# A change to a kernel

A Trainium2 kernel in Tile for eight cores. Each change is traced through the code before it is run; then its result is given, and at the end why.

## The inputs

From the reference program:

~~~python
D_MODEL = 1024
BATCH = 1
SEQ = 2048
DEPTH = 1
D_MIX = D_MODEL
D_CONV = D_MIX // 2
CONV_KERNEL = 31
D_GLA_V = D_MIX - D_CONV
D_GLA_K = D_GLA_V // 2
GLA_HEADS = 4
HEAD_K = D_GLA_K // GLA_HEADS
HEAD_V = D_GLA_V // GLA_HEADS
GATE_RANK = 16
GATE_TAU = 16.0
CHUNK = 64
D_FF = ((8 * D_MODEL + 3 * 256 - 1) // (3 * 256)) * 256
D_IN = 2 * D_CONV + 2 * D_GLA_K + 2 * D_GLA_V + GATE_RANK
EPS = 1e-6
kernel_name = "hybrid_conv_gla_adaln_block"
_drawn_inputs = setup_float32
def setup_float32(seed: int = 0) -> dict:
    key = jax.random.key(0)
    ks = jax.random.split(key, 20)
    f32 = jnp.float32
    def nrm(k, shape, scale):
        return jax.random.normal(k, shape, f32) * scale
    return {
        "x": nrm(ks[0], (BATCH, SEQ, D_MODEL), 1.0),
        "c": nrm(ks[1], (BATCH, D_MODEL), 1.0),
        "w_ada": nrm(ks[2], (DEPTH, D_MODEL, 6 * D_MODEL), D_MODEL ** -0.5),
        "b_ada": nrm(ks[3], (DEPTH, 6 * D_MODEL), 0.02),
        "g_mix": 1.0 + nrm(ks[4], (DEPTH, D_MODEL), 0.02),
        "w_in": nrm(ks[5], (DEPTH, D_MODEL, D_IN), D_MODEL ** -0.5),
        "conv_w": nrm(ks[6], (DEPTH, CONV_KERNEL, D_CONV), CONV_KERNEL ** -0.5),
        "conv_b": nrm(ks[7], (DEPTH, D_CONV), 0.02),
        "ln_g": 1.0 + nrm(ks[8], (DEPTH, D_CONV), 0.02),
        "ln_b": nrm(ks[9], (DEPTH, D_CONV), 0.02),
        "w_a2": nrm(ks[10], (DEPTH, GATE_RANK, D_GLA_K), GATE_RANK ** -0.5),
        "b_a2": nrm(ks[11], (DEPTH, D_GLA_K), 0.02),
        "gla_norm_g": 1.0 + nrm(ks[12], (DEPTH, HEAD_V), 0.02),
        "w_out": nrm(ks[13], (DEPTH, D_MIX, D_MODEL), D_MIX ** -0.5),
        "g_ffn": 1.0 + nrm(ks[14], (DEPTH, D_MODEL), 0.02),
        "w_ffn_in": nrm(ks[15], (DEPTH, D_MODEL, 2 * D_FF), D_MODEL ** -0.5),
        "w_ffn_out": nrm(ks[16], (DEPTH, D_FF, D_MODEL), D_FF ** -0.5),
        "w_ada_final": nrm(ks[17], (D_MODEL, 2 * D_MODEL), D_MODEL ** -0.5),
        "b_ada_final": nrm(ks[18], (2 * D_MODEL,), 0.02),
        "g_final": 1.0 + nrm(ks[19], (D_MODEL,), 0.02),
    }
def setup_float32(seed=0):
    import zlib
    import numpy as np
    out = dict(_drawn_inputs(seed))
    spreads = {}
    factors = {'g_mix': 4.868,
     'conv_b': 48.919,
     'ln_g': 64.0,
     'ln_b': 64.0,
     'b_a2': 8.0,
     'gla_norm_g': 8.0,
     'g_ffn': 15.584,
     'g_final': 9.499,
     'b_ada_final': 3.147}
    for name, (base, spread) in spreads.items():
        noise = np.random.default_rng([zlib.crc32(name.encode()), seed]).standard_normal(out[name].shape)
        drawn = base * np.exp(spread * noise) if base else spread * noise
        out[name] = __import__('jax').numpy.asarray(drawn.astype(out[name].dtype))
    for name, factor in factors.items():
        out[name] = (out[name] * factor).astype(out[name].dtype)
    return out
def setup_inputs():
    return {k: jnp.asarray(v).astype(jnp.bfloat16) for k, v in setup_float32(0).items()}
~~~

## The kernel

This version passes the check below.

~~~python
import math
import ml_dtypes
import numpy as np
from concourse import bass, mybir
from concourse.libnrt import PhysicalAddress
from concourse.replica_groups import get_dma_mask_from_physical, logical_to_physical_core_id
F32 = mybir.dt.float32
BF = mybir.dt.bfloat16
I32 = mybir.dt.int32
ACT = mybir.ActivationFunctionType
ALU = mybir.AluOpType
ENG = mybir.EngineType
NR = 8
TOK = 256
D = 1024
KC = 8
HALO = 32
W = TOK + HALO
UW = W + 2
ZW = TOK + 28
DFF = 2816
NF = DFF // 128
EPS = 1e-6
O_CV, O_CG, O_Q, O_K, O_V, O_OG, O_A = 0, 512, 1024, 1280, 1536, 2048, 2560
CLAMP = 40.0 * 16.0
CORES = ("core_a", "core_b", "hbm")
SPLIT = 4
def input_shard_spec():
    return {
        "c": (None, CORES),
        "w_ada": (None, CORES, None),
        "w_ada_final": (CORES, None),
    }
def kernel(tc, ins, outs):
    nc = tc.nc
    G = [list(range(NR))]
    out = outs[0]
    cb_np = np.zeros((128, 128 + 128 + 32 + 516), dtype=np.float32)
    cb_np[:, 0:128] = np.eye(128)
    cb_np[:, 128:256] = np.triu(np.ones((128, 128)))
    cb_np[:, 256:288] = np.tile(np.eye(32), (4, 1))
    for p in range(36):
        cb_np[p, 288 + p % 4] = 1.0
        cb_np[p, 292 + 128 * (p % 4): 292 + 128 * (p % 4) + 128] = 1.0
    cb_d = nc.inline_tensor(cb_np.astype(ml_dtypes.bfloat16), name="cb_c")
    rank_np = np.zeros((NR, 128, 16), dtype=np.float32)
    for r in range(NR):
        rank_np[r, :, :r] = 1.0
        rank_np[r, :, 8] = 1.0 if r else 0.0
        for p in range(128):
            if p < 32:
                rank_np[r, p, 12 + p % 4] = 1.0
    rank_d = nc.inline_tensor(rank_np, name="rank_c")
    V, S, P, PE, SP = nc.vector, nc.scalar, nc.gpsimd, nc.tensor, nc.sync
    def after(ins, dep):
        tc.add_manual_dep(ins.ins, dep.ins.name, mybir.DependencyInfo(mybir.DependencyClass.Sync, mybir.DependencyReason.DATA), reason="pace")
    def T(pool, shape, dt, name, **kw):
        return pool.tile(list(shape), dt, name=name, tag=kw.pop("tag", name), **kw)
    with (
        tc.sbuf_pool(name="cst", bufs=1) as cst,
        tc.sbuf_pool(name="wgt", bufs=1) as wgt,
        tc.psum_pool(name="ps", bufs=1) as ps,
        tc.manual_schedule(engines={ENG.PE, ENG.Activation, ENG.DVE, ENG.SP, ENG.Pool}),
    ):
        def PS(shape, dt, tag, name):
            bufs = {"mm": 4, "tp": 2, "oo": 2}[tag]
            return ps.tile(list(shape), dt, name=name, tag=tag, bufs=bufs)
        def rsq(o, v, add, n):
            P.tensor_scalar(v, v, add, None, ALU.add)
            P.tensor_tensor(o, v, mhalf[:, 0:n], ALU.pow)
        bulk = []
        def load(o, i, deep=3, dep=None):
            d = SP.dma_start(out=o, in_=i)
            if dep is not None:
                after(d, dep)
            if len(bulk) >= deep:
                after(d, bulk[-deep])
            bulk.append(d)
        base_cm = tc.sbuf_pool(name="base", bufs=1)
        base = base_cm.__enter__()
        win = T(base, [128, KC, 2576], BF, "win")
        wada = [T(base, [128, 2048], BF, "wada%d" % i, tag="wada", bufs=3) for i in range(3)]
        cwz = T(base, [128, 16, 8], BF, "cwz")
        dgz = T(base, [128, 16, 8, 32], BF, "dgz")
        hT = T(base, [128, KC, W], BF, "hT")
        wa2 = T(base, [16, 256], BF, "wa2")
        gnb = T(base, [128, 128], BF, "gnb")
        evB = [T(cst, [36, 512], BF, "evB%d" % i) for i in range(3)]
        front_cm = tc.sbuf_pool(name="front", bufs=1)
        front = front_cm.__enter__()
        cstb = T(cst, [128, 804], BF, "cstb")
        ident, maskb, id32, sel4, selr = cstb[:, 0:128], cstb[:, 128:256], cstb[:, 256:288], cstb[0:36, 288:292], cstb[0:36, 292:804]
        ccol = T(cst, [128, 1], BF, "ccol")
        S.dma_start(out=ccol[:], in_=ins["c"][0, :].unsqueeze(1))
        SP.dma_start(out=wada[0][:], in_=ins["w_ada"][0, :, 0:2048])
        pid = nc.sync.partition_id()
        xt = T(cst, [128, 2, D], BF, "xt")
        xh = T(front, [HALO, D], BF, "xh")
        xr = ins["x"][0, bass.ds(pid * TOK, TOK), :].rearrange("(b p) d -> p b d", p=128)
        SP.dma_start(out=xt[:, 0, :], in_=xr[:, 0, :])
        SP.dma_start(out=xh[:], in_=ins["x"][0, bass.ds((pid * TOK + (2048 - HALO)) % 2048, HALO), :])
        SP.dma_start(out=xt[:, 1, :], in_=xr[:, 1, :])
        prm = T(front, [26, 128], BF, "prm")
        cwr = T(front, [128, 128], BF, "cwr")
        mhalf = T(cst, [128, 8], F32, "mhalf")
        P.memset(mhalf[:], -0.5)
        P.memset(cwr[:], 0.0)
        S.dma_start(out=cstb[:], in_=cb_d[:, :])
        S.dma_start(out=prm[2:18, :], in_=ins["b_ada"][0, 0:2048].rearrange("(a b) -> a b", b=128))
        cf = T(cst, [128, 1], F32, "cf")
        S.activation(cf[:], ccol[:], ACT.Silu)
        S.dma_start(out=prm[18:26, :], in_=ins["g_mix"][0, :].rearrange("(a b) -> a b", b=128))
        wv = ins["w_in"][0, :, :].rearrange("(k p) n -> p k n", p=128)
        def load_in(c0, c1, k0=0, k1=KC, dep=None):
            load(win[:, k0:k1, c0:c1], wv[:, k0:k1, c0:c1], dep=dep)
        load_in(O_A, O_A + 16)
        SP.dma_start(out=wa2[:], in_=ins["w_a2"][0, :, :])
        SP.dma_start(out=prm[0:2, :], in_=ins["b_a2"][0, :].rearrange("(a b) -> a b", b=128))
        rk = T(cst, [128, 16], F32, "rk")
        onesf = T(cst, [128, 256], F32, "onesf")
        V.memset(onesf[:], 1.0)
        ss = T(cst, [128, 3], F32, "ss")
        V.memset(ss[:], 1.0)
        onesm = T(cst, [128, 128], BF, "onesm")
        V.memset(onesm[:], 1.0 / 512.0)
        cact = T(cst, [128, 32], BF, "cact")
        V.tensor_copy(cact[:], cf[:].to_broadcast([128, 32]))
        def mod_partial(w, name, dt, pool):
            p = PS([128, 512], F32, "mm", "pm_" + name)
            for j in range(4):
                PE.matmul(p[32 * j: 32 * j + 32, :], lhsT=cact[:], rhs=w[:, 512 * j: 512 * j + 512], start=True, stop=True, tile_position=(0, 32 * j))
            sb = T(pool, [128, 512], dt, "sm_" + name)
            return p, sb
        junk = T(front, [128, D], BF, "junk")
        junk2 = T(front, [128, D], BF, "junk2")
        rs = T(cst, [128, 3], F32, "rs")
        def x_stats():
            S.activation(junk[0:HALO, :], xh[:], ACT.Square, accum_out=ss[0:HALO, 1:2])
            S.activation(junk[:], xt[:, 1, :], ACT.Square, accum_out=ss[:, 2:3])
            V.tensor_tensor_reduce(junk2[:], xt[:, 0, :], xt[:, 0, :], 1.0, 0.0, ALU.mult, ALU.add, ss[:, 0:1])
            rsq(rs[:, 0:2], ss[:, 0:2], D * EPS, 2)
            rsq(rs[:, 2:3], ss[:, 2:3], D * EPS, 1)
        evA = T(front, [32, 512], BF, "evA")
        pmA, smA = mod_partial(wada[0], "A", BF, front)
        S.copy(smA[:, 0:256], pmA[:, 0:256])
        smA_done = V.tensor_copy(smA[:, 256:512], pmA[:, 256:512])
        load_in(O_K, O_K + 256, dep=smA_done)
        load_in(O_V, O_V + 512, 0, 4)
        load_in(O_V, O_V + 512, 4, 8)
        with tc.collective(replica_groups=G, shared_outs=[evA[:]], sems=1) as cc:
            inc = cc.remote_dma_broadcast_einops(evA[:], smA[0:128:32, :], remote_sem=cc.sems[0], repeat="R p f -> S (R p) f")
            x_stats()
            cc.wait_inc(cc.sems[0], inc, acquire=[evA[:]])
        xn = T(front, [128, 2, D], BF, "xn")
        xnh = T(front, [HALO, D], BF, "xnh")
        V.tensor_scalar(xn[:, 0, :], xt[:, 0, :], rs[:, 0:1], None, ALU.mult)
        V.tensor_scalar(xnh[:], xh[:], rs[0:HALO, 1:2], None, ALU.mult)
        prmT = T(cst, [128, 26], F32, "prmT")
        prm2T = T(cst, [128, 20], F32, "prm2T")
        cbT, lgT, lbT = (prm2T[:, a:a + 4] for a in (8, 12, 16))
        ba2T = prmT[:, 0:2]
        g32 = T(cst, [128, 16], F32, "g32")
        nb2 = T(cst, [128, 2], F32, "nb2")
        xT = [PS([128, 3, W], BF, "oo", "xT0"), PS([128, 3, W], BF, "oo", "xT1"), PS([128, 2, W], BF, "tp", "xT2")]
        def warm_up(n):
            p = PS([128, 512], F32, "mm", "pwarm")
            for _ in range(n):
                PE.matmul(p[:], lhsT=onesm[:], rhs=wada[0][:, 0:512], start=True, stop=True)
        def x_transpose(b):
            for k in range(KC):
                PE.transpose(xT[k // 3][:, k % 3, HALO + 128 * b: HALO + 128 * b + 128], xn[:, b, 128 * k: 128 * k + 128], ident)
        warm_up(4)
        pr0 = PS([128, 64], BF, "mm", "pr0")
        PE.transpose(pr0[:, 0:26], prm[:], ident[0:26, 0:26])
        V.tensor_copy(prmT[:], pr0[:, 0:26])
        V.tensor_scalar(g32[:, 0:8], prmT[:, 18:26], 32.0, None, ALU.mult)
        V.tensor_scalar(nb2[:], ba2T, -1.0, None, ALU.mult)
        mA = PS([128, 4, 4], F32, "mm", "mA")
        for cc_ in range(4):
            PE.matmul(mA[:, cc_, :], lhsT=evA[:, 128 * cc_: 128 * cc_ + 128], rhs=sel4[0:32, :], start=True, stop=True)
        warm_up(3)
        x_transpose(0)
        for k in range(KC):
            PE.transpose(xT[k // 3][:, k % 3, 0:HALO], xnh[:, 128 * k: 128 * k + 128], ident[0:HALO, 0:HALO])
        V.tensor_scalar(xn[:, 1, :], xt[:, 1, :], rs[:, 2:3], None, ALU.mult)
        x_transpose(1)
        mAs = T(cst, [128, 4, 4], F32, "mAs")
        V.tensor_tensor(mAs[:], mA[:].rearrange("p c j -> p j c"), prmT[:, 2:18].rearrange("p (j c) -> p j c", c=4), ALU.add)
        sh1 = mAs[:, 0:2, :].rearrange("p j c -> p (j c)")
        A1 = T(cst, [128, 8], F32, "A1")
        V.scalar_tensor_tensor(A1[:], mAs[:, 2:4, :].rearrange("p j c -> p (j c)"), 1.0, g32[:, 0:8], ALU.add, ALU.mult)
        for k in range(KC):
            src = xT[k // 3][:, k % 3, :]
            if k not in (1, 3, 6):
                V.tensor_scalar(hT[:, k, :], src, A1[:, k:k + 1], sh1[:, k:k + 1], ALU.mult, ALU.add)
            else:
                S.activation(hT[:, k, :], src, ACT.Identity, bias=sh1[:, k:k + 1], scale=A1[:, k:k + 1])
        front_cm.__exit__(None, None, None)
        mid_cm = tc.sbuf_pool(name="mid", bufs=1)
        mid = mid_cm.__enter__()
        load_in(O_Q, O_Q + 256)
        load(wada[1][:], ins["w_ada"][0, :, 2048:4096])
        load(wada[2][:], ins["w_ada"][0, :, 4096:6144])
        wada.append(T(base, [128, 2048], BF, "wada3", tag="wada", bufs=3))
        load(wada[3][:], ins["w_ada_final"][:, :])
        prm2 = T(mid, [20, 128], BF, "prm2")
        cwr = T(mid, [128, 128], BF, "cwr2")
        P.memset(cwr[:], 0.0)
        SP.dma_start(out=cwr[0:124, :], in_=ins["conv_w"][0, :, :].rearrange("k (b c) -> (k b) c", c=128))
        SP.dma_start(out=prm2[0:8, :], in_=ins["g_ffn"][0, :].rearrange("(a b) -> a b", b=128))
        SP.dma_start(out=prm2[8:12, :], in_=ins["conv_b"][0, :].rearrange("(a b) -> a b", b=128))
        SP.dma_start(out=prm2[12:16, :], in_=ins["ln_g"][0, :].rearrange("(a b) -> a b", b=128))
        SP.dma_start(out=prm2[16:20, :], in_=ins["ln_b"][0, :].rearrange("(a b) -> a b", b=128))
        SP.dma_start(out=rk[:], in_=rank_d[bass.ds(pid, 1), :, :].rearrange("o p f -> p (o f)"))
        for h in range(2):
            load_in(O_CG + 256 * h, O_CG + 256 * h + 256)
            load_in(O_CV + 256 * h, O_CV + 256 * h + 256)
        for i in range(3):
            src = ins["b_ada_final"][:] if i == 2 else ins["b_ada"][0, 2048 * (i + 1): 2048 * (i + 2)]
            SP.dma_start(out=evB[i][32:36, :], in_=src.rearrange("(a b) -> a b", b=512))
        SP.dma_start(out=gnb[:], in_=ins["gla_norm_g"][0, :].partition_broadcast(128))
        load_in(O_OG, O_OG + 512, 0, 4)
        load_in(O_OG, O_OG + 512, 4, 8)
        gfb = T(cst, [128, D], BF, "gfb")
        wout = T(wgt, [128, KC, D], BF, "wout")
        wov = ins["w_out"][0, :, :].rearrange("(k p) n -> p k n", p=128)
        wfi = ins["w_ffn_in"][0, :, :].rearrange("(k p) n -> p k n", p=128)
        wg, wu = [], []
        def load_ffn(g, pool=wgt, tag="", bufs=3):
            a = T(pool, [128, KC, 256], BF, "wg%d" % g, tag="wg" + tag, bufs=bufs)
            b = T(pool, [128, KC, 256], BF, "wu%d" % g, tag="wu" + tag, bufs=bufs)
            load(a[:], wfi[:, :, g * 256: g * 256 + 256])
            load(b[:], wfi[:, :, DFF + g * 256: DFF + g * 256 + 256])
            wg.append(a)
            wu.append(b)
        def proj_T(col, m, n0, name):
            p = PS([128, W - n0], F32, "mm", name)
            for k in range(KC):
                PE.matmul(p[0:m, :], lhsT=win[:, k, col: col + m], rhs=hT[:, k, n0:], start=k == 0, stop=k == KC - 1)
            return p
        evG = T(mid, [128, NR, 260], BF, "evG")
        ccm = tc.collective(replica_groups=G, shared_outs=[evG[:]] + [e[0:32, :] for e in evB], sems=2)
        cc = ccm.__enter__()
        pa = proj_T(O_A, 16, HALO, "pa")
        aT = T(mid, [16, TOK], BF, "aT")
        S.copy(aT[:], pa[0:16, :])
        qs = T(mid, [128, 4, 128], BF, "qs")
        ks = T(mid, [128, 4, 128], BF, "ks")
        for hp in range(2):
            p = proj_T(O_K + 128 * hp, 128, HALO, "pk")
            V.tensor_copy(ks[:, 2 * hp: 2 * hp + 2, :], p[:].rearrange("p (b t) -> p b t", b=2))
        zp = PS([128, 2, TOK], F32, "mm", "zp")
        for hp in range(2):
            PE.matmul(zp[:, hp, :], lhsT=wa2[:, 128 * hp: 128 * hp + 128], rhs=aT[:], start=True, stop=True)
        sp_ = T(mid, [128, 2, TOK], F32, "sp_")
        C = T(mid, [128, 4, 128], F32, "C")
        for hp in range(2):
            S.activation(sp_[:, hp, :], zp[:, hp, :], ACT.Softplus, bias=nb2[:, hp:hp + 1], scale=-1.0)
            V.tensor_tensor_scan(C[:, 2 * hp: 2 * hp + 2, :].rearrange("p a t -> p (a t)"), onesf[:], sp_[:, hp, :], 0.0, ALU.mult, ALU.add)
        warm = T(mid, [128, 1], F32, "warm")
        S.activation(warm[:], nb2[:, 0:1], ACT.Exp, scale=0.0)
        C4 = C[:].rearrange("p a (i t) -> p (a i) t", t=32)
        Cend = C[:].rearrange("p (h b) t -> p h b t", b=2)[:, :, :, 127]
        dU = T(mid, [128, 4, 128], F32, "dU", tag="f2", bufs=2)
        V.tensor_tensor(dU[:], C[:], C[:, :, 127:128].to_broadcast([128, 4, 128]), ALU.subtract)
        vv = T(mid, [128, 2, 512], BF, "vv")
        def proj_v(b):
            p = PS([128, 512], F32, "mm", "pv")
            for k in range(KC):
                PE.matmul(p[:], lhsT=hT[:, k, HALO + 128 * b: HALO + 128 * b + 128], rhs=win[:, k, O_V: O_V + 512], start=k == 0, stop=k == KC - 1)
            S.copy(vv[:, b, :], p[:])
        def proj_q(hp):
            p = proj_T(O_Q + 128 * hp, 128, HALO, "pq")
            S.activation(qs[:, 2 * hp: 2 * hp + 2, :], p[:].rearrange("p (b t) -> p b t", b=2), ACT.Copy, scale=0.125)
        proj_v(0)
        eU = T(mid, [128, 4, 128], BF, "eU", tag="e1", bufs=2)
        S.activation(eU[:], dU[:], ACT.Exp, scale=1.0 / 16.0)
        dE = T(mid, [128, 2, 2], F32, "dE")
        V.tensor_copy(dE[:, :, 0], Cend[:, :, 0])
        V.tensor_tensor(dE[:, :, 1], Cend[:, :, 1], Cend[:, :, 0], ALU.subtract)
        De = T(mid, [128, 2, 2], F32, "De")
        S.activation(De[:], dE[:], ACT.Exp, scale=-1.0 / 16.0)
        kU = T(mid, [128, 4, 128], BF, "kU")
        V.tensor_tensor(kU[:], ks[:], eU[:], ALU.mult)
        pay = T(mid, [128, 260], BF, "pay")
        V.tensor_copy(pay[:, 256:258], Cend[:, :, 1])
        V.tensor_tensor(pay[:, 258:260], Cend[:, :, 1], pay[:, 256:258], ALU.subtract)
        Bs = T(mid, [128, 4, 4], F32, "Bs")
        P.memset(Bs[:, 0:4:2, 0:1], 0.0)
        P.tensor_copy(Bs[:, :, 1:4], C[:, :, 31:127:32])
        P.tensor_copy(Bs[:, 1:4:2, 0:1], C[:, 0:4:2, 127:128])
        dI = T(mid, [128, 16, 32], F32, "dI")
        P.tensor_tensor(dI[:], C4, Bs[:].rearrange("p a (i o) -> p (a i) o", o=1).to_broadcast([128, 16, 32]), ALU.subtract)
        dB = T(mid, [128, 4, 128], F32, "dB")
        P.tensor_tensor(dB[:], C[:], Bs[:, :, 0:1].to_broadcast([128, 4, 128]), ALU.subtract)
        dm = T(mid, [128, 16, 32], F32, "dm", tag="f2", bufs=2)
        V.tensor_tensor(dm[:], C4, C4[:, :, 15:16].to_broadcast([128, 16, 32]), ALU.subtract)
        V.tensor_scalar(dm[:], dm[:], CLAMP, -CLAMP, ALU.min, ALU.max)
        proj_v(1)
        em = T(mid, [128, 4, 128], BF, "em", tag="e1", bufs=2)
        ep = T(mid, [128, 4, 128], BF, "ep", tag="e1", bufs=2)
        dmf = dm[:].rearrange("p (a i) t -> p a (i t)", a=4)
        S.activation(em[:], dmf, ACT.Exp, scale=-1.0 / 16.0)
        S.activation(ep[:], dmf, ACT.Exp, scale=1.0 / 16.0)
        proj_q(0)
        pr2 = PS([128, 256], BF, "tp", "pr2")
        PE.transpose(pr2[:, 0:20], prm2[:], ident[0:20, 0:20])
        PE.transpose(pr2[:, 128:256], cwr[:], ident)
        V.tensor_copy(prm2T[:], pr2[:, 0:20])
        V.tensor_scalar(g32[:, 8:16], prm2T[:, 0:8], 32.0, None, ALU.mult)
        cwT = T(mid, [128, 128], BF, "cwT")
        V.tensor_scalar(cwT[:], pr2[:, 128:256], 0.5, None, ALU.mult)
        cw4 = cwT[:].rearrange("p (j s b) -> p s b j", s=4, b=4)
        cz4 = cwz[:].rearrange("p (b q) j -> p q b j", q=4)
        for s_ in range(4):
            for q in range(4):
                P.tensor_copy(cz4[32 * s_: 32 * s_ + 32, q, :, :], cw4[32 * q: 32 * q + 32, s_, :, :])
        kUtp = PS([128, 4, 128], BF, "tp", "kUtp")
        for a in range(4):
            PE.transpose(kUtp[:, a, :], kU[:, a, :], ident)
        kUt = T(mid, [128, 4, 128], BF, "kUt")
        V.tensor_copy(kUt[:], kUtp[:])
        dK = T(mid, [128, 4, 192], F32, "dK")
        koff = {1: 0, 2: 32, 3: 96}
        for i in range(1, 4):
            V.tensor_tensor(dK[:, :, koff[i]: koff[i] + 32 * i], C[:, :, 0: 32 * i], Bs[:, :, i:i + 1].to_broadcast([128, 4, 32 * i]), ALU.subtract)
        proj_q(1)
        smB, smB_done = [], []
        def mod_b(i):
            p, sb = mod_partial(wada[1 + i], "B%d" % i, BF, mid)
            smB_done.append(V.tensor_copy(sb[:], p[:]) if i % 2 else S.copy(sb[:], p[:]))
            smB.append(sb)
        Up = PS([128, 4, 128], F32, "mm", "Up")
        for hp in range(2):
            for b in range(2):
                for h2 in range(2):
                    hd = 2 * hp + h2
                    PE.matmul(Up[64 * h2: 64 * h2 + 64, 2 * hp + b, :], lhsT=kUt[:, 2 * hp + b, 64 * h2: 64 * h2 + 64], rhs=vv[:, b, 128 * hd: 128 * hd + 128], start=True, stop=True)
        mod_b(0)
        U0 = T(mid, [128, 2, 128], F32, "U0")
        V.tensor_copy(U0[:], Up[:].rearrange("p (h b) e -> p h b e", b=2)[:, :, 0, :])
        for hp in range(2):
            V.scalar_tensor_tensor(pay[:, 128 * hp: 128 * hp + 128], U0[:, hp, :], De[:, hp, 1:2], Up[:, 2 * hp + 1, :], ALU.mult, ALU.add)
        inc = cc.remote_dma_broadcast_einops(evG[:], pay[:], remote_sem=cc.sems[0], repeat="R p f -> S p R f")
        mod_b(1)
        mod_b(2)
        incb = 0
        for e, sb in zip(evB, smB):
            incb += cc.remote_dma_broadcast_einops(e[0:32, :], sb[0:128:32, :], remote_sem=cc.sems[1], repeat="R p f -> S (R p) f")
        def taps(eng, g0, n):
            eng.tensor_tensor(dgz[:, g0: g0 + n, :, :].rearrange("p g j c -> p (g j) c"), id32.unsqueeze(1).to_broadcast([128, 8 * n, 32]), cwz[:, g0: g0 + n, :].rearrange("p g j -> p (g j)").unsqueeze(2).to_broadcast([128, 8 * n, 32]), ALU.mult)
        ud = [nc.dram_tensor("ud%d" % h, [128, 2 * UW], BF, kind="Internal").ap() for h in range(2)]
        u = T(mid, [128, 4, UW], BF, "u")
        V.memset(u[:, :, W:UW], 0.0)
        Z = T(mid, [128, 16, ZW], BF, "Z")
        Z4 = Z[:].rearrange("p (b q) t -> p q b t", q=4)
        def conv_in(cb):
            pg = proj_T(O_CG + 128 * cb, 128, 0, "pcg")
            pc = proj_T(O_CV + 128 * cb, 128, 0, "pcv")
            tg = T(mid, [128, W], F32, "tg", bufs=2)
            S.activation(tg[:], pg[:], ACT.Tanh, scale=0.5)
            V.scalar_tensor_tensor(u[:, cb, 0:W], tg[:], 1.0, pc[:], ALU.add, ALU.mult)
        def z_out(h):
            V.tensor_scalar(u[:, 2 * h: 2 * h + 2, 0:HALO], u[:, 2 * h: 2 * h + 2, 0:HALO], rk[:, 8:9], None, ALU.mult)
            SP.dma_start(out=ud[h].rearrange("p (b t) -> p b t", b=2), in_=u[:, 2 * h: 2 * h + 2, :])
        def z_in(h):
            uv = ud[h].rearrange("(q c) (b t) -> c q b t", q=4, b=2)
            for s_ in range(4):
                SP.dma_start(out=Z[32 * s_: 32 * s_ + 32, 8 * h: 8 * h + 8, :].rearrange("c (b q) t -> c b q t", q=4), in_=uv[:, :, :, 2 + s_: 2 + s_ + ZW].rearrange("c q b t -> c b q t"))
        At = [T(mid, [128, 4, 128], BF, "At%d" % h2) for h2 in range(2)]
        for h2 in range(2):
            P.memset(At[h2][:], 0.0)
        Sb = T(mid, [128, 2, 2, 2, 128], BF, "Sb")
        P.memset(Sb[:], 0.0)
        qd = T(mid, [128, 4, 128], BF, "qd")
        kd = T(mid, [128, 4, 128], BF, "kd")
        qI = T(mid, [128, 4, 128], BF, "qI")
        qB = T(mid, [128, 4, 128], BF, "qB")
        eK = T(mid, [128, 4, 192], BF, "eK")
        kI = T(mid, [128, 4, 192], BF, "kI")
        V.tensor_tensor(qd[:], qs[:], em[:], ALU.mult)
        V.tensor_tensor(kd[:], ks[:], ep[:], ALU.mult)
        taps(P, 0, 4)
        cc.wait_inc(cc.sems[0], inc, acquire=[evG[:]])
        cc.wait_inc(cc.sems[1], incb, acquire=[e[0:32, :] for e in evB])
        ccm.__exit__(None, None, None)
        def load_wout(k, dep=None):
            load(wout[:, k:k + 2, :], wov[:, k:k + 2, :], dep=dep)
        load_wout(4, smB_done[-1])
        load_wout(6)
        conv_in(0)
        eI = T(mid, [128, 4, 128], BF, "eI", tag="e1", bufs=2)
        S.activation(eI[:], dI[:].rearrange("p (a i) t -> p a (i t)", a=4), ACT.Exp, scale=-1.0 / 16.0)
        S.activation(eK[:], dK[:], ACT.Exp, scale=1.0 / 16.0)
        V.tensor_tensor(qI[:], qs[:], eI[:], ALU.mult)
        for i in range(1, 4):
            V.tensor_tensor(kI[:, :, koff[i]: koff[i] + 32 * i], ks[:, :, 0: 32 * i], eK[:, :, koff[i]: koff[i] + 32 * i], ALU.mult)
        conv_in(1)
        z_out(0)
        load_wout(0)
        eB = T(mid, [128, 4, 128], BF, "eB", tag="e1", bufs=2)
        S.activation(eB[:], dB[:], ACT.Exp, scale=-1.0 / 16.0)
        V.tensor_tensor(qB[:], qs[:], eB[:], ALU.mult)
        Ctot = T(mid, [128, NR, 2], F32, "Ctot")
        V.tensor_tensor(Ctot[:], evG[:, :, 256:258], evG[:, :, 258:260], ALU.add)
        Tm = T(mid, [128, 2, 8], F32, "Tm")
        V.tensor_tensor(Tm[:].rearrange("p h r -> p r h"), Ctot[:], rk[:, 0:8].unsqueeze(2).to_broadcast([128, 8, 2]), ALU.mult)
        Pm = T(mid, [128, 2, 8], F32, "Pm")
        for hp in range(2):
            V.tensor_tensor_scan(Pm[:, hp, :], onesf[:, 0:8], Tm[:, hp, :], 0.0, ALU.mult, ALU.add)
        V.tensor_tensor(Tm[:], Pm[:], Pm[:, :, 7:8].to_broadcast([128, 2, 8]), ALU.subtract)
        Wr = T(mid, [128, 2, 8], F32, "Wr")
        S.activation(Wr[:], Tm[:], ACT.Exp, scale=1.0 / 16.0)
        taps(P, 4, 3)
        taps(P, 7, 3)
        conv_in(2)
        taps(V, 10, 6)
        z_in(0)
        load_wout(2)
        Wm = T(mid, [128, 8, 2], BF, "Wm")
        V.tensor_tensor(Wm[:].rearrange("p r h -> p h r"), Wr[:], rk[:, 0:8].unsqueeze(1).to_broadcast([128, 2, 8]), ALU.mult)
        V.tensor_scalar(gnb[:], gnb[:], math.sqrt(128.0), None, ALU.mult)
        sL = T(mid, [128, 7, 256], BF, "sL")
        for r in range(7):
            P.tensor_tensor(sL[:, r, :].rearrange("p (h e) -> p h e", e=128), evG[:, r, 0:256].rearrange("p (h e) -> p h e", e=128), Wm[:, r, :].unsqueeze(2).to_broadcast([128, 2, 128]), ALU.mult)
        conv_in(3)
        z_out(1)
        load_ffn(0)
        z_in(1)
        SP.dma_start(out=gfb[:], in_=ins["g_final"][:].partition_broadcast(128))
        load_ffn(1)
        load_ffn(2)
        sg = T(mid, [128, 2, 512], BF, "sg")
        og_s = T(mid, [128, 2, 512], BF, "og_s")
        def out_gate(b):
            p = PS([128, 512], F32, "mm", "pog")
            for k in range(KC):
                PE.matmul(p[:], lhsT=hT[:, k, HALO + 128 * b: HALO + 128 * b + 128], rhs=win[:, k, O_OG: O_OG + 512], start=k == 0, stop=k == KC - 1)
            S.activation(og_s[:, b, :], p[:], ACT.Silu)
            P.tensor_tensor(sg[:, b, :].rearrange("p (h e) -> p h e", e=128), og_s[:, b, :].rearrange("p (h e) -> p h e", e=128), gnb[:].unsqueeze(1).to_broadcast([128, 4, 128]), ALU.mult)
        def row_bcast(ev, j0, tag="mm"):
            r = []
            for j in (j0, j0 + 1):
                p = PS([128, 512], F32, tag, "prow")
                PE.matmul(p[:], lhsT=selr[:, 128 * j: 128 * j + 128], rhs=ev[:], start=True, stop=True)
                r.append(p)
            return r
        gt1 = T(cst, [128, D], BF, "gt1")
        for h, p in enumerate(row_bcast(evB[0], 0)):
            S.copy(gt1[:, 512 * h: 512 * h + 512], p[:])
        mB = PS([128, 2, 4, 4], F32, "tp", "mB")
        for i in range(2):
            for cc_ in range(4):
                PE.matmul(mB[:, i, cc_, :], lhsT=evB[i][:, 128 * cc_: 128 * cc_ + 128], rhs=sel4, start=True, stop=True)
        mBs = T(cst, [128, 2, 4, 4], F32, "mBs")
        A2 = T(cst, [128, 8], F32, "A2")
        sh2 = mBs[:, 0, 2:4, :].rearrange("p j c -> p (j c)")
        V.tensor_copy(mBs[:], mB[:].rearrange("p i c j -> p i j c"))
        V.scalar_tensor_tensor(A2[:], mBs[:, 1, 0:2, :].rearrange("p j c -> p (j c)"), 1.0, g32[:, 8:16], ALU.add, ALU.mult)
        out_gate(0)
        o = [PS([128, 512], F32, "oo", "o%d" % b) for b in range(2)]
        sc = [PS([128, 4, 128], F32, "mm", "sc%d" % h2) for h2 in range(2)]
        for a in range(4):
            for i in range(4):
                c0 = 32 * i
                for h2 in range(2):
                    r0 = 64 * h2
                    PE.matmul(sc[h2][c0: c0 + 32, a, c0: c0 + 32], lhsT=kd[r0: r0 + 64, a, c0: c0 + 32], rhs=qd[r0: r0 + 64, a, c0: c0 + 32], start=True, stop=True, tile_position=(r0, c0))
        for i in range(1, 4):
            for a in range(4):
                c0 = 32 * i
                for h2 in range(2):
                    r0 = 64 * h2
                    PE.matmul(sc[h2][0: c0, a, c0: c0 + 32], lhsT=kI[r0: r0 + 64, a, koff[i]: koff[i] + c0], rhs=qI[r0: r0 + 64, a, c0: c0 + 32], start=True, stop=True, tile_position=(r0, 0))
        for h2 in range(2):
            for i in range(4):
                c0, n = 32 * i, 32 * i + 32
                V.tensor_tensor(At[h2][0:n, :, c0: c0 + 32], sc[h2][0:n, :, c0: c0 + 32], maskb[0:n, c0: c0 + 32].unsqueeze(1).to_broadcast([n, 4, 32]), ALU.mult)
        out_gate(1)
        Sp = PS([128, 2, 128], F32, "mm", "Sp")
        for r in range(7):
            PE.matmul(Sp[:], lhsT=ident, rhs=sL[:, r, :].rearrange("p (h e) -> p h e", e=128), start=r == 0, stop=r == 6)
        for b in range(2):
            for hd in range(4):
                PE.matmul(o[b][:, 128 * hd: 128 * hd + 128], lhsT=At[hd % 2][:, 2 * (hd // 2) + b, :], rhs=vv[:, b, 128 * hd: 128 * hd + 128], start=hd == 0, stop=False)
        for h2 in range(2):
            r = slice(64 * h2, 64 * h2 + 64)
            S.copy(Sb[r, 0, :, h2, :], Sp[r, :, :])
            for hp in range(2):
                V.scalar_tensor_tensor(Sb[r, 1, hp, h2, :], Sp[r, hp, :], De[r, hp, 0:1], U0[r, hp, :], ALU.mult, ALU.add)
        osum = T(mid, [128, 2, 4], F32, "osum")
        orr = T(mid, [128, 2, 4], F32, "orr")
        yg = T(mid, [128, 2, 512], BF, "yg")
        yT = T(cst, [128, KC, TOK], BF, "yT")
        for b in range(2):
            for hp in range(2):
                PE.matmul(o[b][:, 256 * hp: 256 * hp + 256], lhsT=qB[:, 2 * hp + b, :], rhs=Sb[:, b, hp, :, :].rearrange("p h e -> p (h e)"), start=False, stop=hp == 1)
            for hd in range(4):
                oj = T(mid, [128, 128], BF, "oj", bufs=2)
                S.activation(oj[:], o[b][:, 128 * hd: 128 * hd + 128], ACT.Square, accum_out=osum[:, b, hd:hd + 1])
        def gla_norm(b):
            rsq(orr[:, b, :], osum[:, b, :], 128.0 * EPS, 4)
            for hd in range(4):
                V.scalar_tensor_tensor(yg[:, b, 128 * hd: 128 * hd + 128], o[b][:, 128 * hd: 128 * hd + 128], orr[:, b, hd:hd + 1], sg[:, b, 128 * hd: 128 * hd + 128], ALU.mult, ALU.mult)
        def gla_out(b):
            tpy = PS([128, 4, 128], BF, "tp", "tpy")
            for hd in range(4):
                PE.transpose(tpy[:, hd, :], yg[:, b, 128 * hd: 128 * hd + 128], ident)
            S.copy(yT[:, 4:8, 128 * b: 128 * b + 128], tpy[:])
        uc = T(mid, [128, 2, 4, 128], BF, "uc")
        dc = T(mid, [128, 2, 4, 128], BF, "dc")
        d2 = T(mid, [128, 2, 4, 128], BF, "d2")
        lr = T(mid, [128, 2], F32, "lr")
        lv = T(mid, [128, 2], F32, "lv")
        def conv(b):
            for cb in range(4):
                p = PS([128, 128], F32, "mm", "pcv2")
                for j in range(8):
                    for q in range(4):
                        PE.matmul(p[32 * q: 32 * q + 32, :], lhsT=dgz[:, 4 * cb + q, j, :], rhs=Z[:, 4 * cb + q, 128 * b + 4 * j: 128 * b + 4 * j + 128], start=j == 0, stop=j == 7, tile_position=(0, 32 * q))
                S.activation(uc[:, b, cb, :], p[:], ACT.Identity, bias=cbT[:, cb:cb + 1])
        def ln_mean(b):
            p = PS([128, 128], F32, "tp", "pmean")
            for cb in range(4):
                PE.matmul(p[:], lhsT=onesm[:], rhs=uc[:, b, cb, :], start=cb == 0, stop=cb == 3)
            V.tensor_tensor(dc[:, b, :, :], uc[:, b, :, :], p[:].unsqueeze(1).to_broadcast([128, 4, 128]), ALU.subtract)
            S.activation(d2[:, b, :, :], dc[:, b, :, :], ACT.Square)
        def ln_var(b):
            p = PS([128, 1], F32, "tp", "pvar")
            for cb in range(4):
                PE.matmul(p[:], lhsT=d2[:, b, cb, :], rhs=onesm[:, 0:1], start=cb == 0, stop=cb == 3)
            V.tensor_scalar(lv[:, b:b + 1], p[:], EPS, None, ALU.add)
            P.tensor_tensor(lr[:, b:b + 1], lv[:, b:b + 1], mhalf[:, 0:1], ALU.pow)
        def ln_out(b):
            p = PS([128, 128], F32, "tp", "prs")
            dgr = T(mid, [128, 128], F32, "dgr", bufs=2)
            V.tensor_scalar(dgr[:], ident, lr[:, b:b + 1], None, ALU.mult)
            PE.matmul(p[:], lhsT=onesf[:, 0:128], rhs=dgr[:], start=True, stop=True)
            tn = T(mid, [128, 4, 128], F32, "tn", tag="f2", bufs=2)
            V.tensor_tensor(tn[:], dc[:, b, :, :], p[:].unsqueeze(1).to_broadcast([128, 4, 128]), ALU.mult)
            for cb in range(4):
                S.activation(yT[:, cb, 128 * b: 128 * b + 128], tn[:, cb, :], ACT.Silu, bias=lbT[:, cb:cb + 1], scale=lgT[:, cb:cb + 1])
        pm = {}
        def mix(b, k0):
            for h in range(2):
                if k0:
                    pm[b, h] = PS([128, 512], F32, "mm", "pmix")
                for k in range(k0, k0 + 4):
                    PE.matmul(pm[b, h][:], lhsT=yT[:, k, 128 * b: 128 * b + 128], rhs=wout[:, k, 512 * h: 512 * h + 512], start=k == 4, stop=k == 3)
        def fold(k, eng=P):
            eng.tensor_tensor(wout[:, k, :], wout[:, k, :], gt1[:], ALU.mult)
        fold(4, V)
        fold(5, V)
        fold(2)
        conv(0)
        gla_norm(0)
        ln_mean(0)
        fold(6, V)
        conv(1)
        gla_norm(1)
        gla_out(0)
        ln_var(0)
        fold(3)
        fold(7, V)
        ln_mean(1)
        gla_out(1)
        ln_out(0)
        mix(0, 4)
        ln_var(1)
        fold(0, V)
        ln_out(1)
        fold(1, V)
        mix(1, 4)
        mid_cm.__exit__(None, None, None)
        base_cm.__exit__(None, None, None)
        late_cm = tc.sbuf_pool(name="late", bufs=1, reuse_waits="tile")
        late = late_cm.__enter__()
        for g in range(3, 6):
            load_ffn(g, late, "x")
        wfoA = T(late, [128, 14, D], BF, "wfoA")
        wfoB = T(late, [128, 8, D], BF, "wfoB")
        wfov = ins["w_ffn_out"][0, :, :].rearrange("(k p) n -> p k n", p=128)
        def wrow(r, n):
            return wfoA[:, r:r + n, :] if r < 14 else wfoB[:, r - 14: r - 14 + n, :]
        def load_out(a, b):
            for r in range(a, b, 2):
                load(wrow(r, 2), wfov[:, r:r + 2, :])
        load_out(0, 6)
        x2 = T(late, [128, 2, D], F32, "x2")
        h2T = T(late, [128, KC, TOK], BF, "h2T")
        ss2 = T(late, [128, 2, 2], F32, "ss2")
        r2 = T(late, [128, 2], F32, "r2")
        v2 = T(late, [128, 2], F32, "v2")
        hn = [T(late, [128, D], BF, "hn%d" % b) for b in range(2)]
        def norm2a(b):
            V.tensor_scalar(v2[:, b:b + 1], ss2[:, b, 0:1], ss2[:, b, 1:2], D * EPS, ALU.add, ALU.add)
            P.tensor_tensor(r2[:, b:b + 1], v2[:, b:b + 1], mhalf[:, 0:1], ALU.pow)
            V.tensor_scalar(hn[b][:, 0:512], x2[:, b, 0:512], r2[:, b:b + 1], None, ALU.mult)
            S.activation(hn[b][:, 512:1024], x2[:, b, 512:1024], ACT.Copy, scale=r2[:, b:b + 1])
        def norm2b(b):
            tph = PS([128, KC, 128], BF, "tp", "tph")
            for k in range(KC):
                PE.transpose(tph[:, k, :], hn[b][:, 128 * k: 128 * k + 128], ident)
            for k in range(KC):
                dst = h2T[:, k, 128 * b: 128 * b + 128]
                if k % 3 != 2:
                    V.tensor_scalar(dst, tph[:, k, :], A2[:, k:k + 1], sh2[:, k:k + 1], ALU.mult, ALU.add)
                else:
                    S.activation(dst, tph[:, k, :], ACT.Identity, bias=sh2[:, k:k + 1], scale=A2[:, k:k + 1])
        for b in range(2):
            mix(b, 0)
            for h in range(2):
                hs = slice(512 * h, 512 * h + 512)
                V.tensor_tensor(x2[:, b, hs], pm[b, h][:], xt[:, b, hs], ALU.add)
                jk = T(late, [128, 512], BF, "jk", bufs=2)
                S.activation(jk[:], x2[:, b, hs], ACT.Square, accum_out=ss2[:, b, h:h + 1])
            norm2a(b)
        at = T(late, [128, NF, TOK], BF, "at")
        def ffn(f, t0, t1):
            g, c0, n = f // 2, 128 * (f % 2), t1 - t0
            pg = PS([128, n], F32, "mm", "pg")
            pu = PS([128, n], F32, "mm", "pu")
            for k in range(KC):
                PE.matmul(pg[:], lhsT=wg[g][:, k, c0: c0 + 128], rhs=h2T[:, k, t0:t1], start=k == 0, stop=k == KC - 1)
            for k in range(KC):
                PE.matmul(pu[:], lhsT=wu[g][:, k, c0: c0 + 128], rhs=h2T[:, k, t0:t1], start=k == 0, stop=k == KC - 1)
            sl = T(late, [128, TOK], F32, "sl", bufs=3)
            S.activation(sl[:, 0:n], pg[:], ACT.Silu)
            V.tensor_tensor(at[:, f, t0:t1], sl[:, 0:n], pu[:], ALU.mult)
        gt2 = T(cst, [128, D], BF, "gt2")
        shf = T(cst, [128, D], BF, "shf")
        Gf = T(cst, [128, D], BF, "Gf")
        def row_out(dst, ev, j0):
            for h, p in enumerate(row_bcast(ev, j0, "oo")):
                S.copy(dst[:, 512 * h: 512 * h + 512], p[:])
        def row_gf():
            for h, p in enumerate(row_bcast(evB[2], 2, "oo")):
                gf32 = T(late, [128, 512], F32, "gf32", bufs=1)
                S.activation(gf32[:], p[:], ACT.Copy, bias=32.0, scale=32.0)
                P.tensor_tensor(Gf[:, 512 * h: 512 * h + 512], gf32[:], gfb[:, 512 * h: 512 * h + 512], ALU.mult)
        norm2b(0)
        ffn(0, 0, 128)
        ffn(1, 0, 128)
        norm2b(1)
        ffn(2, 0, 128)
        ffn(3, 0, 128)
        for f in range(SPLIT):
            ffn(f, 128, 256)
        load_ffn(6)
        load_out(6, 10)
        load_ffn(7)
        load_out(10, 14)
        load_ffn(8)
        load_ffn(9, late, "x")
        load_out(14, 18)
        load_ffn(10, late, "x")
        load_out(18, 22)
        folds = {}
        for f0, n, a, z in ((6, 6, 0, 8), (12, 6, 8, 15), (18, 4, 15, 22)):
            for i, r in enumerate(range(a, z)):
                folds.setdefault(f0 + i * n // (z - a), []).append(r)
        for f in range(SPLIT, NF):
            ffn(f, 0, TOK)
            if f == 4:
                row_out(gt2, evB[1], 2)
            if f == 6:
                row_out(shf, evB[2], 0)
            if f == 8:
                row_gf()
            for r in folds.get(f, []):
                V.tensor_tensor(wrow(r, 1), wrow(r, 1), gt2[:].unsqueeze(1), ALU.mult)
        ss3 = T(late, [128, 2, 2], F32, "ss3")
        v3 = T(late, [128, 2], F32, "v3")
        r3 = T(late, [128, 2], F32, "r3")
        ov = out[0, :, :].rearrange("(r b p) d -> p r b d", r=NR, b=2)
        lands = [T(late, [128, NR, 512], BF, "land%d" % i) for i in range(4)]
        for i in range(4):
            P.memset(lands[i][:], 0.0)
        def send(cc, i, src):
            land = lands[i]
            for arm in tc.SwitchCoreId([ENG.Pool], n=128):
                me = arm.logical % NR
                dst = PhysicalAddress.from_phys(logical_to_physical_core_id(arm.logical - me, arm.node_id_4), node_id=arm.node_id_4)
                mask = get_dma_mask_from_physical(arm.pa.phys, dst.phys) if me else 0xFFFF
                cc.remote_dma(land[:, me, :], src, remote_sem=cc.sems[i], pid=dst.pnc, routing_id=dst.rid, dma_engine_mask=mask)
                if me == 0:
                    tot = 16
                    for r in range(1, NR):
                        s = PhysicalAddress.from_phys(logical_to_physical_core_id(arm.logical + r, arm.node_id_4), node_id=arm.node_id_4)
                        tot += bin(get_dma_mask_from_physical(s.phys, arm.pa.phys)).count("1")
                    cc.wait_inc(cc.sems[i], tot, acquire=[land[:]])
        with tc.collective(replica_groups=G, shared_outs=[l[:] for l in lands], sems=4) as cc:
            for b in range(2):
                x3 = T(late, [128, D], F32, "x3", bufs=2)
                yo = T(late, [128, D], BF, "yo%d" % b, tag="hn%d" % b)
                for h in range(2):
                    hs = slice(512 * h, 512 * h + 512)
                    p = PS([128, 512], F32, "mm", "pfo")
                    for f in range(NF):
                        PE.matmul(p[:], lhsT=at[:, f, 128 * b: 128 * b + 128], rhs=wrow(f, 1)[:, 0, hs], start=f == 0, stop=f == NF - 1)
                    V.tensor_tensor(x3[:, hs], p[:], x2[:, b, hs], ALU.add)
                    jk = T(late, [128, 512], BF, "jk", bufs=2)
                    S.activation(jk[:], x3[:, hs], ACT.Square, accum_out=ss3[:, b, h:h + 1])
                    V.tensor_tensor(x3[:, hs], x3[:, hs], Gf[:, hs], ALU.mult)
                V.tensor_scalar(v3[:, b:b + 1], ss3[:, b, 0:1], ss3[:, b, 1:2], D * EPS, ALU.add, ALU.add)
                P.tensor_tensor(r3[:, b:b + 1], v3[:, b:b + 1], mhalf[:, 0:1], ALU.pow)
                for h in range(2):
                    hs = slice(512 * h, 512 * h + 512)
                    V.scalar_tensor_tensor(yo[:, hs], x3[:, hs], r3[:, b:b + 1], shf[:, hs], ALU.mult, ALU.add)
                    send(cc, 2 * b + h, yo[:, hs])
                    SP.dma_start(out=ov[:, :, b, hs], in_=lands[2 * b + h][:])
        late_cm.__exit__(None, None, None)
~~~

## The check

Each version is built for the chip and then run in the instruction-level simulator with its race detector on. The run must end, and the outputs must be finite and agree with the reference within bounds. A version can fail by a data race, a semaphore race, a deadlock, NaN or inf, wrong values, a read of memory that it has not written, or a refusal by the build. The simulator fills memory that was never written with NaN and refuses most reads of bytes that still belong to an earlier tile. Tile gives a tile its slot at its first write; tiles of one tag take their slots in the order in which the code first writes them, while other ready work may be reordered; a deadlock over slots is found when the kernel is built. The race detector takes semaphore waits and drains, with what follows from them, as order. Queue order serves between TensorE's matmuls and transposes, except in the row-tile case below; on another engine it does not order a compute instruction's write after an earlier compute instruction's read, whatever the distance. It also counts as data races, when nothing orders them, two engines on one PSUM bank and 32-partition quadrant, reads included; two matmuls from different row tiles of one tiling mode into one bank and quadrant; and two Pool instructions in which different Q7 cores both read or both write the same 16 partitions, the cores being counted from each operand's start partition. A wait on an engine's compute instruction covers its earlier compute instructions. Most reads of SBUF or PSUM bytes last written under another tensor's name are refused, padding included.

## Change 1, to the kernel above

~~~diff
--- before.py
+++ after.py
@@ -659,8 +659,32 @@
         for f0, n, a, z in ((6, 6, 0, 8), (12, 6, 8, 15), (18, 4, 15, 22)):
             for i, r in enumerate(range(a, z)):
                 folds.setdefault(f0 + i * n // (z - a), []).append(r)
+        xres = [x2[:, 0, :]]
+        for t0, n in ((0, 64), (64, 32), (96, 32)):
+            w = 8 * n
+            xr_ = T(late, [128, w], F32, "xres%d" % t0)
+            for q in range(128 // n):
+                SP.dma_start(out=xr_[n * q: n * q + n, :], in_=x2[t0: t0 + n, 1, w * q: w * q + w])
+            xres.append(xr_)
+        rsel = {2: T(late, [128, 128], F32, "rsel2"), 4: T(late, [128, 128], F32, "rsel4")}
+        gfs, shs = {1: Gf}, {1: shf}
+        for nq in (2, 4):
+            gfs[nq] = T(late, [128, D // nq], BF, "gfs%d" % nq)
+            shs[nq] = T(late, [128, D // nq], BF, "shs%d" % nq)
+        def last_layouts():
+            for i in range(2):
+                P.tensor_tensor(rsel[2][:, 64 * i: 64 * i + 64], ident[:, 0:64], ident[:, 64:128], ALU.add)
+            P.tensor_copy(rsel[4][:].rearrange("p (a c) -> p a c", c=32), id32.unsqueeze(1).to_broadcast([128, 4, 32]))
+            for nq in (2, 4):
+                n, w = 128 // nq, D // nq
+                for q in range(nq):
+                    r = slice(n * q, n * q + n)
+                    P.tensor_copy(gfs[nq][r, :], Gf[r, w * q: w * q + w])
+                    P.tensor_copy(shs[nq][r, :], shf[r, w * q: w * q + w])
         for f in range(SPLIT, NF):
             ffn(f, 0, TOK)
+            if f == 10:
+                last_layouts()
             if f == 4:
                 row_out(gt2, evB[1], 2)
             if f == 6:
@@ -669,16 +693,13 @@
                 row_gf()
             for r in folds.get(f, []):
                 V.tensor_tensor(wrow(r, 1), wrow(r, 1), gt2[:].unsqueeze(1), ALU.mult)
-        ss3 = T(late, [128, 2, 2], F32, "ss3")
-        v3 = T(late, [128, 2], F32, "v3")
-        r3 = T(late, [128, 2], F32, "r3")
-        ov = out[0, :, :].rearrange("(r b p) d -> p r b d", r=NR, b=2)
-        lands = [T(late, [128, NR, 512], BF, "land%d" % i) for i in range(4)]
-        for i in range(4):
-            P.memset(lands[i][:], 0.0)
+        PIECES = ((0, 128), (128, 64), (192, 32), (224, 32))
+        PIECE_COLS = [8 * n for _, n in PIECES]
+        lands = [T(late, [128, NR, w], BF, "land%d" % i) for i, w in enumerate(PIECE_COLS)]
         def send(cc, i, src):
             land = lands[i]
-            for arm in tc.SwitchCoreId([ENG.Pool], n=128):
+            t0, n = PIECES[i]
+            for arm in tc.SwitchCoreId([ENG.Pool, ENG.SP], n=128):
                 me = arm.logical % NR
                 dst = PhysicalAddress.from_phys(logical_to_physical_core_id(arm.logical - me, arm.node_id_4), node_id=arm.node_id_4)
                 mask = get_dma_mask_from_physical(arm.pa.phys, dst.phys) if me else 0xFFFF
@@ -689,24 +710,36 @@
                         s = PhysicalAddress.from_phys(logical_to_physical_core_id(arm.logical + r, arm.node_id_4), node_id=arm.node_id_4)
                         tot += bin(get_dma_mask_from_physical(s.phys, arm.pa.phys)).count("1")
                     cc.wait_inc(cc.sems[i], tot, acquire=[land[:]])
-        with tc.collective(replica_groups=G, shared_outs=[l[:] for l in lands], sems=4) as cc:
-            for b in range(2):
-                x3 = T(late, [128, D], F32, "x3", bufs=2)
-                yo = T(late, [128, D], BF, "yo%d" % b, tag="hn%d" % b)
-                for h in range(2):
-                    hs = slice(512 * h, 512 * h + 512)
-                    p = PS([128, 512], F32, "mm", "pfo")
+                    w = PIECE_COLS[i]
+                    for q in range(128 // n):
+                        SP.dma_start(out=out[0, :, q * w: q * w + w].rearrange("(r t) d -> t r d", r=NR)[t0: t0 + n, :, :], in_=land[n * q: n * q + n, :, :])
+        with tc.collective(replica_groups=G, shared_outs=[l[:] for l in lands], sems=len(PIECES)) as cc:
+            for i, (t0, n) in enumerate(PIECES):
+                w, nq = PIECE_COLS[i], 128 // n
+                x3 = xres[i]
+                yo = T(late, [128, D], BF, "yo%d" % i, tag="hn%d" % (i % 2))[:, 0:w]
+                ss3 = T(late, [128, 2], F32, "ss3_%d" % i)
+                v3 = T(late, [128, 1], F32, "v3_%d" % i)
+                r3 = T(late, [128, 1], F32, "r3_%d" % i)
+                for h in range(2 if n == 128 else 1):
+                    m = min(w, 512)
+                    hs = slice(m * h, m * h + m)
+                    p = PS([128, m], F32, "mm", "pfo")
                     for f in range(NF):
-                        PE.matmul(p[:], lhsT=at[:, f, 128 * b: 128 * b + 128], rhs=wrow(f, 1)[:, 0, hs], start=f == 0, stop=f == NF - 1)
-                    V.tensor_tensor(x3[:, hs], p[:], x2[:, b, hs], ALU.add)
+                        for q in range(nq):
+                            c0 = m * (h + q)
+                            PE.matmul(p[n * q: n * q + n, :], lhsT=at[:, f, t0: t0 + n], rhs=wrow(f, 1)[:, 0, c0: c0 + m], start=f == 0, stop=f == NF - 1, **({"tile_position": (0, n * q)} if nq > 1 else {}))
+                    V.tensor_tensor(x3[:, hs], p[:], xres[i][:, hs], ALU.add)
                     jk = T(late, [128, 512], BF, "jk", bufs=2)
-                    S.activation(jk[:], x3[:, hs], ACT.Square, accum_out=ss3[:, b, h:h + 1])
-                    V.tensor_tensor(x3[:, hs], x3[:, hs], Gf[:, hs], ALU.mult)
-                V.tensor_scalar(v3[:, b:b + 1], ss3[:, b, 0:1], ss3[:, b, 1:2], D * EPS, ALU.add, ALU.add)
-                P.tensor_tensor(r3[:, b:b + 1], v3[:, b:b + 1], mhalf[:, 0:1], ALU.pow)
-                for h in range(2):
-                    hs = slice(512 * h, 512 * h + 512)
-                    V.scalar_tensor_tensor(yo[:, hs], x3[:, hs], r3[:, b:b + 1], shf[:, hs], ALU.mult, ALU.add)
-                    send(cc, 2 * b + h, yo[:, hs])
-                    SP.dma_start(out=ov[:, :, b, hs], in_=lands[2 * b + h][:])
+                    S.activation(jk[:, 0:m], x3[:, hs], ACT.Square, accum_out=ss3[:, h:h + 1])
+                    V.tensor_tensor(x3[:, hs], x3[:, hs], gfs[nq][:, hs], ALU.mult)
+                if nq == 1:
+                    V.tensor_scalar(v3[:], ss3[:, 0:1], ss3[:, 1:2], D * EPS, ALU.add, ALU.add)
+                else:
+                    pss = PS([128, 1], F32, "tp", "pss")
+                    PE.matmul(pss[:], lhsT=rsel[nq][:], rhs=ss3[:, 0:1], start=True, stop=True)
+                    V.tensor_scalar(v3[:], pss[:], D * EPS, None, ALU.add)
+                P.tensor_tensor(r3[:], v3[:], mhalf[:, 0:1], ALU.pow)
+                V.scalar_tensor_tensor(yo, x3[:], r3[:], shs[nq][:], ALU.mult, ALU.add)
+                send(cc, i, yo)
         late_cm.__exit__(None, None, None)
~~~

### Trace

1. Hunks in order.
 - Hunk 1: new tiles `xres0/64/96`, `rsel2/4`, `gfs2/4`, `shs2/4` in `late`; ten SP DMAs out of `x2[:, 1]`; `last_layouts()` on Pool.
 - Also in hunk 1: the call at `f == 10`.
 - Hunk 2: `ss3/v3/r3`, `ov` and the `lands` memsets go; lands become 1024, 512, 256 and 256 wide; the switch gains SP.
 - Hunk 3: four pieces of 128, 64, 32 and 32 tokens; output DMAs inside the `me == 0` arm; column-tiled matmuls; `pss` on tag `tp`; `yo0..3` on tags `hn0/hn1`.

2. Space. The old total is close to the limit, so it is added with each tile rounded to 32 B per partition.
 - `cst`: 25280.
 - `wgt`: 16384 + 24576 = 40960.
 - `late`, unchanged part: wgx/wux 24576, wfoA 28672, wfoB 16384, x2 8192, h2T 4096, ss2/r2/v2 96, hn 4096, jk 2048, at 11264, sl 3072, gf32 2048, which is 104544.
 - New part: lands 32768, xres 2048 + 1024 + 1024, rsel 1024, gfs and shs 3072, twelve small tiles 384, which is 41344.
 - Total 212128, against 208 KiB = 212992. It fits by 864 B; the dropped `x3` pair (8192) paid for the growth.

3. Residual copies. For (64, 32), w = 256, and `xr_[32q: 32q+32]` takes `x2[64:96, 1, 256q: 256q+256]` for q = 0..3, so all 128 partitions are written. For (0, 64), w = 512 and q = 0, 1. `x2` block 1 is written earlier in the code. On SP they queue behind `load_ffn(10, late, "x")`, which waits for the slot of group 4, free after `ffn(9)`. Nothing before the last projection needs `xres`, so no cycle forms.

4. Matmuls.
 - Piece 0: nq = 1, h = 0, 1, c0 = 512h, output `p[0:128]`.
 - Piece 1: m = 512, q = 0, 1, `p[64q: 64q+64]`, `tile_position` (0, 64q), c0 = 512q.
 - Piece 3: m = 256, q = 3 gives `p[96:128]`, columns 768..1023, tokens 224..255.
 - Does one q's `start` wipe another's sum? The Trainium skill's PSUM page says a first matmul clears bits only in the written 32-partition quadrants of the bank. The q outputs lie in separate quadrants, so each sum survives. All use row tile 0, so the row-tile rule is untouched.

5. Sum of squares. `rsel[2][k, m]` is 1 when k = m mod 64, from `ident[:, 0:64] + ident[:, 64:128]`; `rsel[4]` repeats `id32`. The fp32 matmul with `ss3[:, 0:1]` sums the nq partial sums of one token into each of its partitions. With nq > 1 only h = 0 runs, and `accum_out` writes column 0. `pss` covers 128 partitions before `v3` reads them. Arithmetic agrees: `(p + x2)`, times Gf, times r3, plus shf, with column blocks 256q or 512q in `gfs`, `shs` and `xr_` alike.

6. Output. `land[n*q: n*q+n]` holds columns `q*w`, and the destination view [t, r, d] is cut at `t0: t0+n`: shapes [n, 8, w] on both sides. Does an unset `land` get read? The reads now sit only in the `me == 0` arm, after `cc.wait_inc(cc.sems[i], tot, acquire=[land[:]])`, and all eight cores fill `land[:, me, :]`. Other cores no longer write `out`. The old code gave them only zeros there (their lands held no data), so their copies could not have matched a reference; how the check treats an unwritten copy is not printed.

7. `yo2` takes the slot of `yo0` on `hn0`, while the send of `yo0` may still read. The slot's release depends on every accessor of `yo0`, the remote DMA among them. How its local completion is counted inside switch arms is not printed. SP in the arm waits after Pool's wait; core 0 holds its Pool until a piece has arrived, and the other cores do not wait for that arrival here, so no cycle appears.

8. Pool instructions in `last_layouts`, neighbour by neighbour. Operands start at partitions other than 0:
 - nq = 2: `P.tensor_copy(gfs[2][64q: ...], Gf[64q: 64q+64, 512q: 512q+512])`.
 - nq = 4: `P.tensor_copy(gfs[4][32q: ...], Gf[32q: 32q+32, 256q: 256q+256])`.
 Destinations are disjoint within each tile. Are the sources? nq = 2, q = 0 reads `Gf[0:64, 0:512]`; counted from start 0, core 2 reads partitions 32..47. nq = 4, q = 1 reads `Gf[32:64, 256:512]`; counted from start 32, core 0 reads partitions 32..47. Columns 256..511 are common to both.
 The same happens at nq = 2, q = 1 (start 64, core 2 at 96..111, columns 512..1023) against nq = 4, q = 3 (start 96, core 0 at 96..111, columns 768..1023). `shf` repeats both pairs.

9. Does anything order those pairs? The write of `Gf` by `row_gf` is ordered before all the copies as read-after-write. Between two copies there is no shared written byte: `gfs[2]` and `gfs[4]` are different tiles, and read against read makes no dependency, so no semaphore wait arises from the data. Slot waits on the tiles concern earlier tenants, not the copy just issued. The Trainium skill's GPSIMD page says consecutive Pool instructions are no barrier between the Q7 cores: each starts the next as soon as its own share is done. The check counts two Pool instructions in which different cores both read the same 16 partitions as a race. By its wording, these pairs meet it.

10. Could that rule mean any bytes of the partitions rather than the same ones? The unchanged `cz4` copies write partitions 32..47 with core 0 while `dB` is written there by core 2, in other tiles, so overlap of bytes is what must count. Here the bytes do overlap.

11. Weighing. Space, shapes, banks, values and waits come out right. The one definite conflict with the printed check is the overlapping reads of `Gf` and `shf` by different Q7 cores, met at `f == 10` before the final sends. Doubt remains over whether the detector flags reads alone. Lesser doubts are the unwritten outputs of the other cores and the reuse of `yo0`. The forecast is a data race in the Pool copies of `last_layouts`.

Verdict before the run: it fails with a data race (chance of passing: 42 in 100).

### Result

The version passed the check.

## Why change 1 passed

A near version was refused by the build:

~~~text
ValueError: Not enough space for pool "late" with 154.46875 kb per partition, max_allocated=0 in MemoryType.SB. There was 143.15625 kb per partition left
Pool allocated at kernel.py:655
~~~

From that version to this one:

~~~diff
--- before.py
+++ after.py
@@ -717,6 +717,6 @@
             for i, (t0, n) in enumerate(PIECES):
                 w, nq = PIECE_COLS[i], 128 // n
-                x3 = T(late, [128, w], F32, "x3_%d" % i, tag="x3", bufs=2)
-                yo = T(late, [128, w], BF, "yo%d" % i)
+                x3 = xres[i]
+                yo = T(late, [128, D], BF, "yo%d" % i, tag="hn%d" % (i % 2))[:, 0:w]
                 ss3 = T(late, [128, 2], F32, "ss3_%d" % i)
                 v3 = T(late, [128, 1], F32, "v3_%d" % i)
@@ -741,5 +741,5 @@
                     V.tensor_scalar(v3[:], pss[:], D * EPS, None, ALU.add)
                 P.tensor_tensor(r3[:], v3[:], mhalf[:, 0:1], ALU.pow)
-                V.scalar_tensor_tensor(yo[:], x3[:], r3[:], shs[nq][:], ALU.mult, ALU.add)
-                send(cc, i, yo[:])
+                V.scalar_tensor_tensor(yo, x3[:], r3[:], shs[nq][:], ALU.mult, ALU.add)
+                send(cc, i, yo)
         late_cm.__exit__(None, None, None)
~~~

The tightest place is SBUF space, and two lines keep it: `x3 = xres[i]` and `yo = T(late, [128, D], BF, "yo%d" % i, tag="hn%d" % (i % 2))[:, 0:w]`.

The near version gave `x3` its own tag with `bufs=2`, sized to its largest tile: 2 × 4096 = 8192 B. It also gave `yo0` to `yo3` own slots: 2048 + 1024 + 512 + 512 = 4096 B. Together that is 12288 B, or 12 KiB. The message asks 154.46875 KiB where 143.15625 were left, 11.3125 too many. Less 12 the pool needs 142.46875, and 0.6875 KiB (704 B) stays free. The deciding rule is the builder's space check, in the message; that a tag's slots take its largest tile comes from the language.

The sharing is sound by the code. `V.tensor_tensor(x3[:, hs], p[:], xres[i][:, hs], ALU.add)` overwrites the residual at the addresses it reads, and nothing later needs it. Piece 0 uses `x2[:, 0, :]`, while the `xr_` copies read `x2` block 1. `hn` is last read in `norm2b`, before `yo0` and `yo1`; `yo2` and `yo3` must wait for the release of `yo0` and `yo1`, whose accessors include the sends.

On a chip. No chip run of this version is shown, and a pass in the simulator leaves that open.

The trace in hindsight. Steps 9 to 11 went wrong; the partitions and columns in step 8 are right, and step 11 rested its forecast on steps 9 and 10. Step 9 said "read against read makes no dependency, so no semaphore wait arises from the data", but no printed line shows which waits the builder puts between Pool copies whose operands start at different partitions. The overlapping reads of `Gf` and `shf` are real; the run reported no race on them, and what orders them, if anything does, is not printed. Step 10 met a sign against the forecast, `cz4` and `dB` putting different cores on partitions 32..47 in the passing kernel, and explained it away by narrowing the rule to shared bytes.

Step 2's `late` total, 145888 B, is confirmed. Its slack of 864 B is not: the message leaves 146592 B, so 704 B.

Step 7 erred that core 0 "holds its Pool": `cc.wait_inc` by default executes nothing and holds no engine, inside a switch arm too; later accesses of `land` wait, here the output DMAs on SP. So there is no Pool wait for SP to come after, as that step also had it. It also left the `yo0` reuse open, and no step examined the in-place `x3`.

To carry over. When a change enlarges a nearly full pool, total its tags in bytes, then check that each reused slot or in-place result has no reader left. Do not forecast a race merely because the printed code shows no wait where the builder places the waits.
